# Two transformer layers mixing convolution, differential attention, latent attention and an MLP

A Trainium2 kernel in Tile, and a series of changes to it. Each change is traced through the code, then its result is given.

The kernel keeps 384 tokens feature-major and runs two layers, each made of `mixers` (convolution, differential attention and latent attention, gated and summed) and `mlp`. Weights, except layer 1's modulation weights in `modwT`, stream from one packed DRAM array as pieces keyed in `WOFF`; `split` turns each piece that is not a modulation piece into a high and a low part, and `passes` multiplies them in three matmuls that accumulate in PSUM. Modulation vectors live in `modT`: layer 0's come from `mod_unit` on the tensor engine, layer 1's from `mod_block` on the vector engine, which is interleaved with layer 0's `mlp`. The parts are Python generators that are advanced in turn, which fixes the program order. Tiles take slots from tagged pools, and the recorded dependencies between reads and writes order the engines.

## The inputs

The reference program's inputs, by name, type and shape:

~~~text
x_prompt: float32 [1, 128, 1024]
x_sample: float32 [1, 256, 1024]
cache_diff_k: float32 [1, 2, 128, 4, 128]
cache_diff_v: float32 [1, 2, 128, 4, 128]
cache_mla_ckv: float32 [1, 2, 128, 256]
cache_mla_kpe: float32 [1, 2, 128, 32]
c: float32 [1, 1024]
c_ctx: float32 [1024]
mod_w: float32 [2, 1024, 6144]
mod_b: float32 [2, 6144]
norm1_g: float32 [2, 1024]
w_in: float32 [2, 1024, 6304]
conv_dw: float32 [2, 31, 512]
conv_b: float32 [2, 512]
conv_norm_g: float32 [2, 512]
w_conv_out: float32 [2, 512, 1024]
diff_q_norm: float32 [2, 64]
diff_k_norm: float32 [2, 64]
diff_lambda: float32 [2, 4, 64]
diff_subln: float32 [2, 128]
w_diff_out: float32 [2, 512, 1024]
mla_q_a_norm: float32 [2, 384]
mla_kv_a_norm: float32 [2, 256]
w_uq: float32 [2, 384, 768]
w_ukv: float32 [2, 256, 1024]
mla_q_norm: float32 [2, 96]
mla_k_norm: float32 [2, 96]
w_mla_out: float32 [2, 512, 1024]
w_out: float32 [2, 1024, 1024]
norm2_g: float32 [2, 1024]
w_up: float32 [2, 1024, 4096]
w_down: float32 [2, 4096, 1024]
~~~

## The kernel

This version passes the check below. Parts that the changes do not touch are left out, as marked.

~~~python
import math
from contextlib import ExitStack
import numpy as np
import concourse.bacc as bacc
import concourse.bass as bass
import concourse.tile as tile
from concourse import mybir
from concourse.bass_utils import run_bass_kernel_spmd
from concourse.masks import make_identity
F32 = mybir.dt.float32
F32R = mybir.dt.float32r
I32 = mybir.dt.int32
BF16 = mybir.dt.bfloat16
AF = mybir.ActivationFunctionType
ALU = mybir.AluOpType
AX = mybir.AxisListType
PSUM = bass.MemoryType.PSUM
P = 128
D = 1024
KD = 8
L = 2
NP = 128
NS = 256
T = NP + NS
NT = 3
NK = 512
CB = 4
CK = 31
PAD = 15
UW = PAD + NP + PAD + NS + PAD
ZW = UW - 2 * PAD
ZSEG = ((0, 0, NP), (NP + PAD, NP, NS))
ZTOK = (0, NP + PAD, 2 * NP + PAD)
DH = 4
MH = 8
FB = 32
EPS = 1e-6
GRID_W = 64
SEGS = ((0, NP, 0), (NP, T, 1))
PV = {}
_o = 0
for _n, _w in (("n1", 8), ("n2", 8), ("modb", 48), ("cb", CB), ("cg", CB), ("dw", CB * CK),
               ("qa", 3), ("kva", 2), ("dq", 1), ("sub", 1), ("mq", 1), ("mk", 1)):
    PV[_n] = (_o, _o + _w)
    _o += _w
PVW = _o
ROW = {}
_o = 0
for _n, _w in (("dq", 64), ("dk", 64), ("mqt", 32), ("mkt", 32), ("lam", 256)):
    ROW[_n] = (_o, _o + _w)
    _o += _w
ROWW = _o
RT = {"dc": (0, 64), "dsn": (64, 128), "mc": (128, 160), "msn": (160, 192)}
RTW = 192
AB = 3
MODS = ((0, 1), (2, 5), (3, 4))
def weight_pieces():
    out = []
    def add(key, name, l, nkb, cols, per):
        for i, k0 in enumerate(range(0, nkb, per)):
            out.append(((l, *key, i), name, l, range(k0, min(k0 + per, nkb)), cols))
    def r(a, n):
        return list(range(a, a + n))
    def mod(l, s):
        for p in range(KD):
            add(("mod", s, p), "mod_w", l, KD, r(1024 * MODS[s][0] + P * p, P) + r(1024 * MODS[s][1] + P * p, P), 4)
    mod(0, 0)
    for l in range(L):
        for i in range(1 if l == 0 else AB):
            add(("u", i), "w_in", l, KD, r(512 + P * i, P) + r(P * i, P), 4)
        for c in range(2):
            for i in range(3):
                add(("qkv", i, c), "w_in", l, KD, r(1024 + 512 * i + 256 * c, 256), 4)
        add(("c", 0), "w_in", l, KD, r(2560, 256), 4)
        add(("c", 1), "w_in", l, KD, r(2816, 256), 4)
        add(("c", 2), "w_in", l, KD, r(3072, 160), 4)
        for i in range(1 if l == 0 else AB, 4):
            add(("u", i), "w_in", l, KD, r(512 + P * i, P) + r(P * i, P), 4)
        for g in range(2):
            add(("uq", g), "w_uq", l, 3, r(384 * g, 384), 2)
            add(("ukv", g), "w_ukv", l, 2, r(512 * g, 512), 2)
            for i in range(4):
                add(("g", 1 + g, i), "w_in", l, KD, r(3232 + 1024 * (1 + g) + 256 * i, 256), 4)
            for i in range(4):
                n, w = (("od", "w_diff_out"), ("om", "w_mla_out"))[g]
                add((n, i), w, l, 4, r(256 * i, 256), 4)
        if l == 0:
            mod(0, 2)
            mod(0, 1)
        for i in range(4):
            add(("g", 0, i), "w_in", l, KD, r(3232 + 256 * i, 256), 4)
            add(("oc", i), "w_conv_out", l, 4, r(256 * i, 256), 4)
        for i in range(4):
            add(("wo", i), "w_out", l, KD, r(256 * i, 256), 4)
        for f in range(2):
            for i in range(8):
                add(("up", f, i), "w_up", l, KD, r(2048 * f + 256 * i, 256), 4)
            for i in range(4):
                for j, k0 in enumerate(range(16 * f, 16 * f + 16, 4)):
                    out.append(((l, "dn", f, i, j), "w_down", l, range(k0, k0 + 4), r(256 * i, 256)))
    return out
PIECES = weight_pieces()
WOFF = {}
_o = 0
for _k, _n, _l, _kb, _c in PIECES:
    WOFF[_k] = (_o, len(_kb), len(_c))
    _o += P * len(_kb) * len(_c)
WLEN = _o
PIECE = 1024
W = {"qT": 12, "kT": 20, "s0": 4, "s": 5, "t": 4, "od": 8, "mq": 10, "mk": 10, "ms": 7.5, "mt": 1.7, "bc": 8}
ENGINES = {mybir.EngineType.PE, mybir.EngineType.Activation, mybir.EngineType.DVE}
SLOT = {"z": 400, "tmp": 400, "tmpA": 400, "x": 388}
AHEAD = 400
SLOTS = {"h": 16, "z": 5, "ot": 3, "o": 12, "cq": 10, "G": 16, "tmp": 3, "tmpA": 2, "e": 3, "eT": 2, "x": 16}
PBANKS = {"mm": 3, "sc": 2, "tw": 1, "ta": 1, "av": 1}
TE = T + 2
class Body:
    def __init__(self, ctx, tc, t):
# ... lines 119 to 121 left out
        self.n = 0
        self.todo, self.flags, self.pre = [], set(), {}
        self.cp = ctx.enter_context(tc.tile_pool(name="cp", bufs=1))
        self.wp = ctx.enter_context(tc.tile_pool(name="wp", bufs=1))
        self.hp = ctx.enter_context(tc.tile_pool(name="hp", bufs=1))
        self.dp = ctx.enter_context(tc.tile_pool(name="dp", bufs=1, space=bass.MemoryType.DRAM))
        self.ps = ctx.enter_context(tc.tile_pool(name="ps", bufs=1, space=PSUM))
    def nm(self, s):
        self.n += 1
        return f"{s}_{self.n}"
    def tl(self, pool, shape, tag, bufs=1, dt=F32):
        return pool.tile(shape, dt, tag=tag, name=self.nm(tag), bufs=bufs)
    def slot(self, tag, w=T, dt=F32):
        t = (self.xp if tag == "x" else self.hp).tile([P, SLOT.get(tag, T)], dt, tag=tag, name=self.nm(tag), bufs=SLOTS[tag])
        return t[:, :w]
    def psum(self, tag):
        return self.ps.tile([P, 512], F32, tag=tag, name=self.nm(tag),
                            bufs=PBANKS[tag])
    def raw(self, key, pool=None):
        off, nk, nc_ = WOFF[key]
        w = self.tl(pool or self.wp, [P, PIECE], "wr", 8 if pool else 4)
        with self.tc.high_priority(AHEAD):
            self.nc.sync.dma_start(
                out=w[:, : nk * nc_],
                in_=self.t["wts"][off : off + P * nk * nc_].rearrange("(p n) -> p n", p=P),
            )
        return w, nk, nc_
    def piece(self, key):
        if key in self.pre:
            return self.pre.pop(key)
        return self.split(self.raw(key))
    def split(self, raw):
        w, nk, nc_ = raw
        n = nk * nc_
        hi = self.tl(self.wp, [P, PIECE], "wh", 4, F32R)
        lo = self.tl(self.wp, [P, PIECE], "wl", 3, F32R)
        with self.tc.high_priority(AHEAD):
            self.A.copy(hi[:, :n], w[:, :n])
            self.V.tensor_tensor(lo[:, :n], w[:, :n], hi[:, :n].bitcast(F32), ALU.subtract)
        return (hi[:, :n].rearrange("p (k c) -> p k c", k=nk),
                lo[:, :n].rearrange("p (k c) -> p k c", k=nk))
    def passes(self, ps, ah, al, bh, bl, start, stop):
        self.E.matmul(ps, ah, bh, start=start, stop=False)
        self.E.matmul(ps, ah, bl, start=False, stop=False)
        self.E.matmul(ps, al, bh, start=False, stop=stop)
    def fm(self, pss, keys, act, n=T, cols=((0, P), (P, 2 * P)), first=True, last=True, k_outer=False):
        k0, nk = 0, len(act)
        for key in keys:
# ... lines 170 to 192 left out
    def after(self, n, f):
        self.todo.append([n, f])
# ... lines 195 to 199 left out
    def weave(self, main, *sides):
        st = [[g, 0, None] for g in sides]
        def step(e):
            if e[2] and e[2] not in self.flags:
                return False
# ... lines 205 to 236 left out
    def rsqrt(self, v, n):
        V = self.V
        h = self.tl(self.hp, [P, 48], "nwh", 2, I32)[:, :n]
        y = self.tl(self.hp, [P, 48], "nwy", 4)[:, :n]
        a = self.tl(self.hp, [P, 48], "nwa", 2)[:, :n]
        V.tensor_scalar(h, v.bitcast(I32), 1, None, op0=ALU.logical_shift_right)
        V.tensor_scalar(y.bitcast(I32), h, -1, 0x5F3759DF, op0=ALU.mult, op1=ALU.add)
        for _ in range(3):
            V.tensor_tensor(a, y, y, ALU.mult)
            V.scalar_tensor_tensor(a, a, -0.5, v, ALU.mult, ALU.mult)
            V.scalar_tensor_tensor(y, a, 1.5, y, ALU.add, ALU.mult)
        return y
    def rstd_bc(self, acc, toks):
        V = self.V
        st = self.psum("tw")
        for i, o in enumerate(toks):
            self.E.matmul(st[:, i : i + 1], acc[:, o : o + P], self.ones[:, :1], start=True, stop=True)
        v = self.tl(self.hp, [P, 4], "nwv", 2)
        V.tensor_scalar(v[:, :NT], st[:, :NT], EPS, None, op0=ALU.add)
        y = self.rsqrt(v[:, :NT], NT)
        dg = self.slot("tmp")
        for i in range(NT):
            V.tensor_scalar(dg[:, i * P : (i + 1) * P], self.ident, y[:, i : i + 1], None, op0=ALU.mult)
        yield W["bc"]
        bc = self.psum("tw")
        self.E.matmul(bc[:, :T], self.ones, dg, start=True, stop=True)
        yield 1
        return bc
    def square_acc(self, acc, src, scale, first, w=T, tag="tmp"):
        if first:
            self.A.activation(acc[:, :w], src, AF.Square, scale=scale)
        else:
            s = self.slot(tag, ZW)
            self.A.activation(s[:, :w], src, AF.Square, scale=scale)
            self.V.tensor_tensor(acc[:, :w], acc[:, :w], s[:, :w], ALU.add)
    def hl(self, tag="h", w=T):
        return self.slot(tag, w, F32R), self.slot(tag, w, F32R)
    def mod_unit(self, l, s, p, pool=None):
        V, E = self.V, self.E
        ps = self.psum("mm")
        for h in range(2):
            w, _, n = self.raw((l, "mod", s, p, h), pool)
            for j in range(4):
                E.matmul(ps[32 * j : 32 * j + 32, :256], self.cond[:, 4 * h + j, :], w[:, j * 256 : j * 256 + 256],
                         start=h == 0, stop=h == 1, tile_position=(0, 32 * j))
        m = self.tl(pool, [P, 256], "m", 5) if pool else self.slot("tmpA", 256)
        self.A.copy(m, ps[:, :256])
        def rest():
            pt = self.psum("tw")
            for i in range(2):
                E.matmul(pt[:, 2 * i : 2 * i + 2], m[:, i * P : i * P + P], self.sel, start=True, stop=True)
            for i in range(2):
                b = 8 * MODS[s][i] + p
                V.tensor_scalar(self.modT[l][:, b, :], pt[:, 2 * i : 2 * i + 2],
                                self.pv[l][:, PV["modb"][0] + b : PV["modb"][0] + b + 1], None, op0=ALU.add)
        if pool:
            return rest
        self.after(4, rest)
    def mod_block(self, l, b):
        V = self.V
        w = self.tl(self.xp, [P, D], "wm", 2)
        with self.tc.high_priority(AHEAD):
            self.nc.sync.dma_start(out=w, in_=self.t["modwT"][l - 1, b * P : b * P + P, :])
        for c in range(2):
            j = self.tl(self.xp, [P, D], "wj", 1, BF16)
            V.scalar_tensor_tensor(j, w, 1.0, self.srow[:, c, :], ALU.mult, ALU.mult,
                                   accum_out=self.modT[l][:, b, c : c + 1])
        V.tensor_scalar(self.modT[l][:, b, :], self.modT[l][:, b, :],
                        self.pv[l][:, PV["modb"][0] + b : PV["modb"][0] + b + 1], None, op0=ALU.add)
    def scale_vec(self, l, blk, gname):
        a = self.tl(self.cp, [P, KD, 2], "scv", 2)
        g = self.pv[l][:, PV[gname][0] : PV[gname][1]]
        self.V.scalar_tensor_tensor(a, self.modT[l][:, blk : blk + KD, :], 1.0,
                                    g.unsqueeze(2).to_broadcast([P, KD, 2]), ALU.add, ALU.mult)
        return a
    def norm_consts(self, l, gname, sh, sc):
        self.na = self.scale_vec(l, sc, gname)
        self.nb = self.modT[l][:, sh : sh + KD, :]
    def ahead(self, b):
        V, A = self.V, self.A
# ... lines 317 to 323 left out
        return hi, lo
    def norm_block(self, b, bc):
        g = self.norm_steps(b, bc)
        next(g)
        return next(g)
    def norm_steps(self, b, bc):
        hi, lo = self.hl()
        t = self.slot("tmpA")
# ... lines 332 to 339 left out
        yield hi, lo
    def rstd_sb(self, ahead=AHEAD):
        r = self.slot("G")
        with self.tc.high_priority(ahead):
            bc = self.finish(self.rstd_bc(self.acc, (0, P, 2 * P)))
            self.A.copy(r, bc[:, :T])
        return r
    def g_tile(self):
        return self.slot("G")
    def residual(self, l, ps, b, gate, ahead, sq):
        x = self.x[b]
        for s, e, c in SEGS:
            self.V.scalar_tensor_tensor(x[:, s:e], ps[:, s:e], self.modT[l][:, gate + b, c : c + 1],
                                        x[:, s:e], ALU.mult, ALU.add)
        if ahead:
            self.ah.append(self.ahead(b))
        if sq:
            if b == 0:
                self.acc = self.slot("z", ZW)
            self.square_acc(self.acc, x, 1.0 / 32.0, b == 0)
    def setup(self):
        nc, t, V = self.nc, self.t, self.V
        sp = ExitStack()
        self.sp = sp.enter_context(self.tc.tile_pool(name="sp", bufs=1))
        self.sp_close = sp.close
        craw = self.tl(self.cp, [P, KD, 2], "craw")
        self.cond = self.tl(self.cp, [P, KD, 32], "cond")
        th = self.tl(self.cp, [P, KD, 2], "cth")
        with self.tc.high_priority(1 << 16):
            nc.scalar.dma_start(out=craw, in_=t["cond"])
            V.memset(self.cond, 0.0)
            self.A.activation(th, craw, AF.Tanh, scale=0.5)
            V.tensor_scalar(th, th, 0.5, 0.5, op0=ALU.mult, op1=ALU.add)
            V.tensor_tensor(self.cond[:, :, 0:2], th, craw, ALU.mult)
        self.pv, self.modT = [], []
        for l in range(L):
            pv = self.tl(self.cp, [P, PVW], f"pv{l}")
            nc.gpsimd.dma_start(out=pv, in_=t["pv"][l])
            self.pv.append(pv)
            self.modT.append(self.tl(self.cp, [P, 48, 2], f"modT{l}"))
        self.x = [self.slot("G") for _ in range(KD)]
        self.xd = self.dp.tile([P, KD, T], F32, name="xd")
        self.ident = self.tl(self.cp, [P, P], "ident")
        make_identity(nc, self.ident)
        self.sel = self.tl(self.cp, [P, 2], "sel")
        V.tensor_reduce(self.sel, self.ident.rearrange("p (j c) -> p c j", j=4)[:, 0:2, :], AX.X, ALU.add)
        self.ones = self.tl(self.cp, [P, P], "ones")
        V.memset(self.ones, 1.0)
        self.rt = self.tl(self.cp, [P, 2, RTW], "rt")
        nc.gpsimd.dma_start(out=self.rt, in_=t["rope"])
        self.u = self.tl(self.cp, [P, CB, UW], "u")
        V.memset(self.u, 0.0)
    def cond_rows(self):
        self.srow = self.tl(self.xp, [P, 2, D], "srow")
        self.nc.gpsimd.dma_start(out=self.srow, in_=self.t["condrow"].partition_broadcast(P))
        for c in range(2):
            for i in range(0, D, 256):
                th = self.slot("tmp", 256)
                v = self.srow[:, c, i : i + 256]
                self.A.activation(th, v, AF.Tanh, scale=0.5)
# ... lines 400 to 406 left out
        def r(n):
            return row[:, ROW[n][0] : ROW[n][1]]
# ... lines 409 to 445 left out
    def rope(self, x, tab, n, w):
        V = self.V
# ... lines 448 to 451 left out
        for i in range(2):
# ... lines 453 to 458 left out
            V.tensor_tensor(x[:, i], x[:, i], tm, ALU.add)
    def sumsq(self, dst, src, scale, n, d, tag="tmp"):
        s = self.slot(tag, ZW)[:, : n * d].rearrange("p (n d) -> p n d", d=d)
        self.A.activation(s, src, AF.Square, scale=scale)
        self.V.tensor_reduce(dst, s, AX.X, ALU.add)
    def qkv(self, l, h, c):
# ... lines 465 to 470 left out
        for i in range(3):
# ... lines 472 to 494 left out
            else:
                xf = xs.rearrange("p t (n d) -> p (t n) d", d=64)
                V.tensor_tensor(xf, xf, y.unsqueeze(2).to_broadcast([P, NT * 4, 64]), ALU.mult)
                dk = self.rowt[:, ROW["dk"][0] : ROW["dk"][1]]
                V.tensor_tensor(x4[:, 0], x4[:, 0], dk.unsqueeze(1).to_broadcast([P, 4, 64]), ALU.mult)
                self.nc.scalar.dma_start(out=t["nk"][l][:, cs], in_=xs[:, 0, :])
                self.rope(x4[:, 1:3], self.tab["dk"], 4, 64)
            d["qk"[i]] = xs
            self.flags.add(f"{'qk'[i]}{c}")
    def qkv_T(self, l, c):
        A, E = self.A, self.E
        d = self.d[c]
        for i in range(2):
            yield f"{'qk'[i]}{c}"
            yield W["qT"] if i == 0 else W["kT"]
            if i == 0:
                dst = d["qT"] = self.tl(self.ap, [P, 2, T], "qT", 3)
            else:
                dst = d["kT"] = self.tl(self.ap, [P, 2, NK], "kT", 3)
                self.nc.gpsimd.dma_start(out=dst[:, :, T:], in_=self.t["ckT"][l][:, 2 * c : 2 * c + 2, :])
            xs = d["qk"[i]]
            for hh in range(2):
                pt = self.psum("tw")
                for j in range(NT):
                    E.transpose(pt[:, j * P : j * P + P], xs[:, j, hh * P : hh * P + P], self.ident)
                if i == 0:
                    a, b = PV["dq"]
                    A.activation(dst[:, hh, 0:P], pt[:, 0:P], AF.Identity, scale=self.pv[l][:, a:b])
                    A.copy(dst[:, hh, P:T], pt[:, P:T])
                else:
# ... lines 525 to 527 left out
    def cproj(self, l, h):
        V, A = self.V, self.A
# ... lines 530 to 555 left out
    def cproj_norms(self, l):
# ... lines 557 to 560 left out
        for i in range(NT):
            E.matmul(st[:, i : i + 1], self.accq[:, i * P : i * P + P], self.ones[:, :1], start=True, stop=True)
        self.cqe = self.tl(self.ap, [P, NT], "cqe", 1)
        V.tensor_scalar(self.cqe, st[:, :NT], EPS, EPS, op0=ALU.add, op1=ALU.mult)
        self.flags.add("cqe")
        yield 2
        bc = yield from self.rstd_bc(self.acck, (0, P, 2 * P))
        cc = self.slot("tmp", 256).rearrange("p (b t) -> p b t", b=2)
        self.nc.sync.dma_start(out=cc, in_=t["cckvT"][l])
        ch = self.tl(self.ap, [P, 2, P], "cch", 1, F32R)
        cl = self.tl(self.ap, [P, 2, P], "ccl", 1, F32R)
        A.copy(ch, cc)
        V.tensor_tensor(cl, cc, ch.bitcast(F32), ALU.subtract)
        self.ckc = [(ch[:, b, :], cl[:, b, :]) for b in range(2)]
        self.ckv = []
        for b in range(2):
            x = self.hold[b]
            g = self.pv[l][:, PV["kva"][0] + b : PV["kva"][0] + b + 1]
            V.scalar_tensor_tensor(x, x, g, bc[:, :T], ALU.mult, ALU.mult)
            self.nc.scalar.dma_start(out=t["nckv"][l][:, b, :], in_=x[:, 0:P])
            hi = self.slot("cq", T, F32R)
            lo = self.slot("cq", T, F32R)
            A.copy(hi, x)
            V.tensor_tensor(lo, x, hi.bitcast(F32), ALU.subtract)
            self.ckv.append((hi, lo))
        yield 4
        pt = self.psum("tw")
        for i in range(NT):
            E.transpose(pt[:, i * P : i * P + 96], self.kx[0:96, i * P : i * P + P], self.ident[0:96, 0:96])
        kss = self.tl(self.ap, [P, 4], "kss", 1)
        pe = self.tl(self.ap, [P, 4, 32], "pe", 1)
        self.nc.sync.dma_start(out=pe[:, 3, :], in_=t["cpe"][l])
        V.tensor_copy(pe[:, 0:3, :], pt[:, :T].rearrange("p (t d) -> p t d", t=NT)[:, :, 64:96])
        self.nc.scalar.dma_start(out=t["npe"][l], in_=pe[:, 0, :])
        sq = self.slot("tmp", P).rearrange("p (t d) -> p t d", t=4)
        V.tensor_tensor(sq, pe, pe, ALU.mult)
        V.tensor_reduce(kss, sq, AX.X, ALU.add)
        V.tensor_scalar(kss, kss, 1.0 / 96.0, EPS, op0=ALU.mult, op1=ALU.add)
        mkt = self.rowt[:, ROW["mkt"][0] : ROW["mkt"][1]]
        pg = self.tl(self.ap, [P, 4, 32], "peg", 1)
        for i in (0, 3):
            V.tensor_tensor(pg[:, i, :], pe[:, i, :], mkt, ALU.mult)
        V.tensor_copy(pg[:, 1:3, :], pe[:, 1:3, :])
        self.rope(pg[:, 1:3, :].unsqueeze(2), self.tab["mkt"], 1, 32)
        self.kpe, self.kss = pg, kss
        self.flags.add("ckv")
    def softmax2(self, q, k, tt, k0, n, scale, s1):
        V, A, E = self.V, self.A, self.E
# ... lines 609 to 632 left out
    def weightsT(self, e, n):
        pt = self.psum("ta")
        for j in range(0, n, P):
            self.E.transpose(pt[:, j : j + P], e[:, j : j + P], self.ident)
        eT = self.slot("eT")
        self.A.copy(eT[:, :n], pt[:, :n])
        return eT
    def to_fm(self, o, gain):
        V, A, E = self.V, self.A, self.E
        pt = self.psum("ta")
        for tt in range(NT):
            E.transpose(pt[:, tt * P : tt * P + P], o[:, tt, :], self.ident)
        hi = self.slot("o", T, F32R)
        lo = self.slot("o", T, F32R)
        if gain is None:
            A.copy(hi, pt[:, :T])
            V.tensor_tensor(lo, pt[:, :T], hi.bitcast(F32), ALU.subtract)
        else:
            A.activation(hi, pt[:, :T], AF.Identity, scale=gain)
            V.scalar_tensor_tensor(lo, pt[:, :T], gain, hi.bitcast(F32), ALU.mult, ALU.subtract)
        return hi, lo
    def diff_attention(self, c):
        V, A, E = self.V, self.A, self.E
# ... lines 656 to 661 left out
        def scores(tt, hd):
            k0, n = (0, P) if tt == 0 else (P, T)
            if hd == 0:
                st[tt] = self.tl(self.ap, [P, 2, 2], "s1", 2)
            s1 = st[tt]
            r = [slice(64 * i, 64 * i + 64) for i in range(2)]
            es = self.softmax2([qT[r[i], hd, :] for i in range(2)], [kT[r[i], hd, :] for i in range(2)],
                               tt, k0, n, qsc[:, 4 * tt + 2 * hd : 4 * tt + 2 * hd + 2], s1[:, hd, :])
            ra = self.tl(self.ap, [P, 1], "ra", 2)
            V.reciprocal(ra, s1[:, hd, 1:2])
            V.scalar_tensor_tensor(ra, ra, s1[:, hd, 0:1], self.neglam, ALU.mult, ALU.mult)
            V.scalar_tensor_tensor(es[0][:, :n], es[1][:, :n], ra, es[0][:, :n], ALU.mult, ALU.add)
            return es[0]
        e = scores(*units[0])
        yield W["s0"]
        for i, (tt, hd) in enumerate(units):
            nxt = scores(*units[i + 1]) if i + 1 < len(units) else None
            yield W["s"]
            k0, n = (0, P) if tt == 0 else (P, T)
            wT = self.weightsT(e, n)
            yield W["t"]
            if hd == 0:
                av = self.psum("av")
            for j in range(n // P):
                E.matmul(av[:, hd * P : hd * P + P], wT[:, j * P : j * P + P],
                         v[:, k0 // P + j, hd * P : hd * P + P], start=j == 0, stop=j == n // P - 1)
            e = nxt
            if hd == 0:
                continue
            s1 = st[tt]
            ms = self.tl(self.ap, [P, 2], "oms", 2)
            a3 = av[:, :256].rearrange("p (h e) -> p h e", h=2)
            self.sumsq(ms, a3, P ** -0.5, 2, P, "tmpA")
            q = self.tl(self.ap, [P, 2], "oss", 2)
            V.scalar_tensor_tensor(q, s1[:, :, 0], EPS, s1[:, :, 0], ALU.mult, ALU.mult)
            V.tensor_tensor(ms, ms, q, ALU.add)
            y = self.rsqrt(ms, 2)
            for k in range(2):
                V.tensor_scalar(o[k][:, tt, :], a3[:, k, :], y[:, k : k + 1], None, op0=ALU.mult)
        yield W["od"]
        for k in range(2):
            self.od.append(self.to_fm(o[k], self.sub))
            yield 2
        self.flags.add(f"od{c}")
    def mla_q(self, l, g):
        V, A = self.V, self.A
        if g == 1:
            yield "mkT0"
        xs = self.tl(self.ap, [P, NT, 384], "tok", 2)
        ss = self.tl(self.ap, [P, NT * 4], "ss", 2)
        pss = [self.psum("mm") for _ in range(NT)]
        yield from self.tm(pss, 384, [(l, "uq", g, 0), (l, "uq", g, 1)], [self.tok(self.cq, tt) for tt in range(NT)])
        yield "cqe"
        for tt, ps in enumerate(pss):
            A.copy(xs[:, tt, :], ps[:, :384])
            s4 = ss[:, 4 * tt : 4 * tt + 4]
            self.sumsq(s4, xs[:, tt, :].rearrange("p (n d) -> p n d", d=96), 96 ** -0.5, 4, 96)
            V.tensor_scalar(s4, s4, self.cqe[:, tt : tt + 1], None, op0=ALU.add)
        x4 = xs.rearrange("p t (n d) -> p t n d", d=96)
        mqt = self.rowt[:, ROW["mqt"][0] : ROW["mqt"][1]]
        V.tensor_tensor(x4[:, 0, :, 64:96], x4[:, 0, :, 64:96], mqt.unsqueeze(1).to_broadcast([P, 4, 32]), ALU.mult)
        self.rope(x4[:, 1:3, :, 64:96], self.tab["mqt"], 4, 32)
        y = self.rsqrt(ss, NT * 4)
        qsc = self.tl(self.ap, [P, NT * 4], "qsc", 3)
        V.tensor_scalar(qsc, y, 96 ** -0.5, None, op0=ALU.mult)
        self.m[g].update(x4=x4, qsc=qsc)
        self.flags.add(f"mq{g}")
    def mla_kv(self, l, g):
        V, A = self.V, self.A
        yield "ckv"
        hi, lo = self.piece((l, "ukv", g, 0))
        vm = self.tl(self.ap, [P, 4, 256], "v", 3)
        ks = []
        for pr in range(2):
            if pr == 1:
                yield f"mqT{g}"
            kr = self.tl(self.ap, [P, 2, 4, 96], "tok", 2)
            ss = self.tl(self.ap, [P, 8], "kmss", 2)
            for i in range(2):
                tt = 2 * pr + i
                ps = self.psum("mm")
                act = self.tok(self.ckv, tt) if tt < NT else self.ckc
                for k in range(2):
                    self.passes(ps, *act[k], hi[:, k, :], lo[:, k, :], k == 0, k == 1)
                    yield 1.3
                p4 = ps.rearrange("p (n d) -> p n d", d=128)
                A.copy(kr[:, i, :, 0:64], p4[:, :, 0:64])
                A.copy(vm[:, tt, :].rearrange("p (n d) -> p n d", d=64), p4[:, :, 64:128])
                s4 = ss[:, 4 * i : 4 * i + 4]
                self.sumsq(s4, kr[:, i, :, 0:64], 96 ** -0.5, 4, 64)
                V.tensor_scalar(s4, s4, self.kss[:, tt : tt + 1], None, op0=ALU.add)
            y = self.rsqrt(ss, 8)
            k8 = kr.rearrange("p i n d -> p (i n) d")
            V.tensor_tensor(k8[:, :, 0:64], k8[:, :, 0:64], y.unsqueeze(2).to_broadcast([P, 8, 64]), ALU.mult)
            V.tensor_tensor(kr[:, :, :, 64:96], self.kpe[:, 2 * pr : 2 * pr + 2, :].unsqueeze(2).to_broadcast([P, 2, 4, 32]),
                            y.rearrange("p (i n) -> p i n", i=2).unsqueeze(3).to_broadcast([P, 2, 4, 32]), ALU.mult)
            ks.append(kr)
        self.m[g].update(ks=ks, vm=vm)
        self.flags.add(f"mk{g}")
    def mla_T(self, l, g):
        A, E = self.A, self.E
        m = self.m[g]
        yield f"mq{g}"
        if g == 1:
            yield "m0"
        yield W["mq"]
        qs = [self.tl(self.ap, [P, 2, T], "qT", 3) for _ in range(2)]
        for hh in range(4):
            pt = self.psum("tw")
            for tt in range(NT):
                E.transpose(pt[0:96, tt * P : tt * P + P], m["x4"][:, tt, hh, :], self.ident)
            A.activation(qs[hh // 2][0:96, hh % 2, :], pt[0:96, :T], AF.Identity,
                         scale=self.pv[l][0:96, PV["mq"][0] : PV["mq"][1]])
            if hh < 3:
                yield 2
        self.flags.add(f"mqT{g}")
        yield f"mk{g}"
        yield W["mk"]
        m["pairs"] = []
        for pr in range(2):
            kT = self.tl(self.ap, [P, 2, NK], "kT", 3)
            for i in range(2):
                hh = 2 * pr + i
                pt = self.psum("tw")
                for tt in range(4):
                    E.transpose(pt[0:96, tt * P : tt * P + P], m["ks"][tt // 2][:, tt % 2, hh, :], self.ident)
                A.activation(kT[0:96, i, :], pt[0:96, :], AF.Identity,
                             scale=self.pv[l][0:96, PV["mk"][0] : PV["mk"][1]])
                yield 2
            m["pairs"].append((qs[pr], kT))
        self.flags.add(f"mkT{g}")
    def mla_attention(self, g):
        V, A, E = self.V, self.A, self.E
        yield f"mkT{g}"
        pairs, vm, qsc = (self.m[g][n] for n in ("pairs", "vm", "qsc"))
        for pr, (qT, kT) in enumerate(pairs):
            o = self.slot("ot").rearrange("p (t e) -> p t e", t=NT)
            for tt in range(NT):
                k0, n = (0, P) if tt == 0 else (P, T)
                s1 = self.tl(self.ap, [P, 2], "ms1", 2)
                es = self.softmax2([qT[0:96, i, :] for i in range(2)], [kT[0:96, i, :] for i in range(2)],
                                   tt, k0, n, qsc[:, 4 * tt + 2 * pr : 4 * tt + 2 * pr + 2], s1)
                yield W["ms"]
                eT = []
                for i in range(2):
                    eT.append(self.weightsT(es[i], n))
                    yield W["mt"]
                av = self.psum("av")
                for i in range(2):
                    hv = (2 * pr + i) * 64
                    for j in range(n // P):
                        E.matmul(av[:, i * 64 : i * 64 + 64], eT[i][:, j * P : j * P + P],
                                 vm[:, k0 // P + j, hv : hv + 64], start=j == 0, stop=j == n // P - 1)
                r = self.tl(self.ap, [P, 2], "mr", 2)
                V.reciprocal(r, s1)
                V.tensor_tensor(o[:, tt, :].rearrange("p (h e) -> p h e", h=2),
                                av[:, :P].rearrange("p (h e) -> p h e", h=2),
                                r.unsqueeze(2).to_broadcast([P, 2, 64]), ALU.mult)
            yield 2
            if g == 1:
# ... lines 822 to 826 left out
    def conv_in(self, l, b, act, rstd=None):
        V, A = self.V, self.A
        n = T if rstd is None else TE
        tag = "sc" if rstd is not None and b == 1 else "mm"
        pg, pa = self.psum(tag), self.psum(tag)
        yield from self.fm((pg, pa), [(l, "u", b, 0), (l, "u", b, 1)], act, n, k_outer=l + b == 0)
        th = self.slot("tmp")
        if rstd is None:
            A.activation(th, pg[:, :T], AF.Tanh, scale=0.5)
        else:
            bias = self.tl(self.cp, [P, 4], "ubias")
            V.tensor_scalar(bias[:, 0:2], pg[:, T:TE], 0.5, None, op0=ALU.mult)
            V.tensor_tensor(th, pg[:, :T], rstd, ALU.mult)
            for s, e, c in SEGS:
                A.activation(th[:, s:e], th[:, s:e], AF.Tanh, scale=0.5, bias=bias[:, c : c + 1])
        if rstd is not None:
            V.tensor_copy(bias[:, 2:4], pa[:, T:TE])
            V.tensor_scalar(th, th, 1.0, None, op0=ALU.add)
            av = self.slot("tmp")
            V.tensor_tensor(av, pa[:, :T], rstd, ALU.mult)
        for (z0, s, n), (_, _, c) in zip(ZSEG, SEGS):
            u = self.u[:, b, PAD + z0 : PAD + z0 + n]
            if rstd is None:
                V.scalar_tensor_tensor(u, th[:, s : s + n], 1.0, pa[:, s : s + n], ALU.add, ALU.mult)
            else:
                V.scalar_tensor_tensor(u, av[:, s : s + n], bias[:, 2 + c : 3 + c], th[:, s : s + n], ALU.add, ALU.mult)
# ... lines 853 to 864 left out
    def conv_norm(self):
        V, A = self.V, self.A
# ... lines 867 to 883 left out
    def gate(self, l, br, i, h):
        out = []
        pss = [self.psum("mm") for _ in range(2)]
        yield from self.fm(pss, [(l, "g", br, i, 0), (l, "g", br, i, 1)], h)
        for ps in pss:
            g = self.g_tile()
            self.A.activation(g, ps[:, :T], AF.Tanh, scale=0.5)
            out.append(g)
        return out
    def branch_out(self, l, key, i, o, gate, m):
        V = self.V
# ... lines 895 to 902 left out
    def first_norm(self):
# ... lines 904 to 907 left out
        def rest(b):
            rests[b]()
            g = PV["n1"][0] + b
            V.tensor_scalar(na[:, b, :], m[:, 8 + b, :], 1.0, self.pv[0][:, g : g + 1], op0=ALU.add, op1=ALU.mult)
# ... lines 912 to 918 left out
        def conv(n):
            for _ in range(n):
                next(cv)
        cv = self.conv_in(0, 0, h)
        with self.tc.manual_schedule(engines=ENGINES):
            for b in range(KD):
                if b == 2:
                    self.acc = self.slot("z", ZW)
                    for k in range(KD):
                        with self.tc.high_priority(AHEAD):
                            self.nc.sync.dma_start(out=self.x[k], in_=self.t["xT"][:, k, :])
                        self.square_acc(self.acc, self.x[k], 1.0 / 32.0, k == 0)
                if b == 5:
                    raws = [self.raw((0, "u", 0, k)) for k in range(2)]
                if b == 6:
                    for k in range(2):
                        self.pre[0, "u", 0, k] = self.split(raws[k])
                rests.append(self.mod_unit(0, 0, b, self.sp))
                if b == 3:
                    rs = self.rstd_bc(self.acc, (0, P, 2 * P))
# ... lines 939 to 956 left out
    def mixers(self, l):
# ... lines 958 to 967 left out
        self.ap = ap.enter_context(self.tc.tile_pool(name=f"ap{l}", bufs=1))
# ... lines 969 to 975 left out
        self.xp = self.xs.enter_context(self.tc.tile_pool(name=f"xp{l}", bufs=1))
# ... lines 977 to 980 left out
        for i in range(4):
            gc = yield from self.gate(l, 0, i, h)
            yield from self.branch_out(l, "oc", i, self.oc, gc, m)
            for b in (2 * i, 2 * i + 1):
                hi, lo = self.hl()
                self.A.activation(hi, m[b], AF.Copy, scale=0.5)
                self.V.scalar_tensor_tensor(lo, m[b], 0.5, hi.bitcast(F32), ALU.mult, ALU.subtract)
                out.append((hi, lo))
                x = self.slot("G")
                self.nc.gpsimd.dma_start(out=x, in_=self.t["xT"][:, b, :] if l == 0 else self.xd[:, b, :])
                self.x.append(x)
        for i in range(4):
            pss = [self.psum("sc" if i % 2 else "mm") for _ in range(2)]
            yield from self.fm(pss, [(l, "wo", i, 0), (l, "wo", i, 1)], out)
            for j, ps in enumerate(pss):
                self.residual(l, ps, 2 * i + j, 16, True, True)
    def dense(self, l, h, m):
        units = [(s, p) for s in (2, 1) for p in range(KD)] if l == 0 else []
        def unit(n):
            for _ in range(n):
                if units:
                    self.mod_unit(0, *units.pop(0))
                    yield 4
        yield from self.qkv(l, h, 0)
        yield from self.qkv(l, h, 1)
        yield from self.cproj(l, h)
        todo = list(range(1 if l == 0 else AB, CB))
        yield from self.conv_in(l, todo.pop(0), h)
        yield from unit(1)
        yield from self.mla_q(l, 0)
        for b in todo:
            yield from self.conv_in(l, b, h)
            yield from unit(1)
        if l == 0:
            yield from self.mla_kv(l, 0)
        for i in range(4):
            m += yield from self.gate(l, 1, i, h)
            yield from unit(1)
            if l > 0 and i == 0:
                yield from self.mla_kv(l, 0)
            if i == (1 if l == 0 else 2):
                yield from self.mla_q(l, 1)
            if i == (2 if l == 0 else 3):
                yield from self.mla_kv(l, 1)
        yield "od1"
        for i in range(4):
            yield from self.branch_out(l, "od", i, self.od, m[2 * i : 2 * i + 2], None)
            yield from unit(1)
        self.flags.add("od")
        gm = []
        for i in range(4):
            gm += yield from self.gate(l, 2, i, h)
            yield from unit(1)
        yield "om1"
        self.conv(l)
        for i in range(4):
            yield from self.branch_out(l, "om", i, self.om, gm[2 * i : 2 * i + 2], m)
            if i == 0:
                self.flags.add("z")
            yield from unit(1)
        yield from unit(len(units))
        yield "oc"
# ... lines 1043 to 1053 left out
            yield from self.mla_attention(g)
    def mlp(self, l):
        V, A = self.V, self.A
        rstd = self.rstd_sb()
        act = self.ah
        last = l + 1 == L
        todo = [] if last else [*range(16), *range(24, 40), *range(16, 24), *range(40, 48)]
        def mod(n):
            for _ in range(n):
                if todo:
                    self.mod_block(l + 1, todo.pop(0))
        for f in range(2):
            fs = []
            for i in range(8):
                pss = [self.psum("sc" if i % 2 else "mm") for _ in range(2)]
                yield from self.fm(pss, [(l, "up", f, i, 0), (l, "up", f, i, 1)], act, TE)
                for ps in pss:
                    r = self.slot("tmp", TE)
                    V.tensor_copy(r[:, T:TE], ps[:, T:TE])
                    V.tensor_tensor(r[:, :T], ps[:, :T], rstd, ALU.mult)
# ... lines 1074 to 1080 left out
                mod(1)
            if f == 1 and not last:
                self.norm_consts(l + 1, "n1", 0, 8)
                self.ah = []
            for i in range(4):
                pp = [self.psum("mm" if i % 2 == 0 else "sc") for _ in range(2)]
                yield from self.fm(pp, [(l, "dn", f, i, j) for j in range(4)], fs)
                for j in range(2):
                    b = 2 * i + j
                    with self.tc.high_priority(2000):
                        self.residual(l, pp[j], b, 40, *[f == 1 and not last] * 2)
                    if f == 1:
                        dst = self.t["yT"] if last else self.xd
                        self.nc.scalar.dma_start(out=dst[:, b, :], in_=self.x[b])
                    mod(2)
    def run(self):
        self.setup()
        for l in range(L):
            if l > 0:
                self.layer_consts(l)
            self.finish(self.mixers(l))
            self.finish(self.mlp(l))
        self.xs.close()
def blocks(a, n):
    return np.ascontiguousarray(np.moveaxis(a.reshape(*a.shape[:-1], n, P), -1, 0))
def rope_tables():
    out = np.zeros((P, 2, RTW), np.float32)
    tok = np.arange(NS)
    pos = np.stack([tok // GRID_W, tok % GRID_W], 1).astype(np.float32)
    for w, cn, sn in ((64, "dc", "dsn"), (32, "mc", "msn")):
# ... lines 1111 to 1119 left out
def arrays(i):
    f = {k: np.asarray(v) for k, v in i.items()}
    a = {}
    wts = np.empty(WLEN, np.float32)
    for key, name, l, kb, cols in PIECES:
        off, nk, nc_ = WOFF[key]
        w = f[name][l][kb[0] * P : (kb[-1] + 1) * P, :]
        c = np.asarray(cols)
        cuts = np.split(c, np.where(np.diff(c) != 1)[0] + 1)
        w = np.concatenate([w[:, q[0] : q[-1] + 1] for q in cuts], 1)
        wts[off : off + P * nk * nc_] = w.reshape(nk, P, nc_).transpose(1, 0, 2).reshape(-1)
    a["wts"] = wts
    x = np.concatenate([f["x_prompt"][0], f["x_sample"][0]], 0)
    a["xT"] = np.ascontiguousarray(x.reshape(T, KD, P).transpose(2, 1, 0))
    cond = np.stack([f["c_ctx"], f["c"][0]], 0)
    a["condrow"] = np.ascontiguousarray(cond)
    a["modwT"] = np.ascontiguousarray(f["mod_w"][1:].transpose(0, 2, 1))
    a["cond"] = np.ascontiguousarray(cond.reshape(2, KD, P).transpose(2, 1, 0))
    pv = np.ones((L, P, PVW), np.float32)
    row = np.empty((L, ROWW), np.float32)
    for l in range(L):
        def put(n, v):
            pv[l, : v.shape[0], PV[n][0] : PV[n][1]] = v
        put("n1", blocks(f["norm1_g"][l], KD))
        put("n2", blocks(f["norm2_g"][l], KD))
        put("modb", blocks(f["mod_b"][l], 48))
        put("cb", blocks(f["conv_b"][l], CB))
        put("cg", blocks(f["conv_norm_g"][l], CB))
# ... lines 1148 to 1165 left out
OUTS = {"yT": (P, KD, T), "nk": (L, P, 512), "nv": (L, P, 512), "nckv": (L, P, 2, P), "npe": (L, P, 32)}
def kernel(**inputs):
    nc = bacc.Bacc("TRN2", target_bir_lowering=False, num_devices=1, dynamic_dma_scratch_size=2048)
    arr = arrays(inputs)
    t = {n: nc.dram_tensor(n, a.shape, mybir.dt.from_np(a.dtype), kind="ExternalInput").ap() for n, a in arr.items()}
    for n, s in OUTS.items():
        t[n] = nc.dram_tensor(n, s, F32, kind="ExternalOutput").ap()
# ... lines 1173 to 1180 left out
~~~

## The check

Each version is built for the chip and then run in the instruction-level simulator with its race detector on. The run must end, and the outputs must be finite and agree with the reference within bounds. A version can fail by a data race (a PSUM bank conflict among them), a semaphore race, a deadlock, NaN or inf, wrong values, a read of memory that it has not written, or a refusal by the build. The simulator fills memory that was never written with NaN and refuses most reads of bytes that still belong to an earlier tile. Tile gives a tile its slot at its first write; tiles of one tag take their slots in the order in which the code first writes them, while other ready work may be reordered; a deadlock over slots is found when the kernel is built.

## Change 1, to the kernel above

~~~diff
--- before.py
+++ after.py
@@ -53,7 +53,7 @@
 RT = {"dc": (0, 64), "dsn": (64, 128), "mc": (128, 160), "msn": (160, 192)}
 RTW = 192
 AB = 3
-MODS = ((0, 1), (2, 5), (3, 4))
+MODS = ((0, 1, 8, 8), (2, 2, 1, 4), (3, 1, 8, 8))
 def weight_pieces():
     out = []
     def add(key, name, l, nkb, cols, per):
@@ -62,8 +62,9 @@
     def r(a, n):
         return list(range(a, a + n))
     def mod(l, s):
-        for p in range(KD):
-            add(("mod", s, p), "mod_w", l, KD, r(1024 * MODS[s][0] + P * p, P) + r(1024 * MODS[s][1] + P * p, P), 4)
+        for p in range(MODS[s][3]):
+            a = MODS[s][0] * D + MODS[s][1] * p * P
+            add(("mod", s, p), "mod_w", l, KD, r(a, P) + r(a + MODS[s][2] * P, P), 4)
     mod(0, 0)
     for l in range(L):
         for i in range(1 if l == 0 else AB):
@@ -271,6 +272,10 @@
             self.V.tensor_tensor(acc[:, :w], acc[:, :w], s[:, :w], ALU.add)
     def hl(self, tag="h", w=T):
         return self.slot(tag, w, F32R), self.slot(tag, w, F32R)
+    @staticmethod
+    def mod_cols(s, p):
+        a, d = MODS[s][0] * KD + MODS[s][1] * p, MODS[s][2]
+        return slice(a, a + d + 1, d)
     def mod_unit(self, l, s, p, pool=None):
         V, E = self.V, self.E
         ps = self.psum("mm")
@@ -284,11 +289,13 @@
         def rest():
             pt = self.psum("tw")
             for i in range(2):
-                E.matmul(pt[:, 2 * i : 2 * i + 2], m[:, i * P : i * P + P], self.sel, start=True, stop=True)
-            for i in range(2):
-                b = 8 * MODS[s][i] + p
-                V.tensor_scalar(self.modT[l][:, b, :], pt[:, 2 * i : 2 * i + 2],
-                                self.pv[l][:, PV["modb"][0] + b : PV["modb"][0] + b + 1], None, op0=ALU.add)
+                E.transpose(pt[:, i * P : i * P + P], m[:, i * P : i * P + P], self.ident)
+            t = self.tl(self.cp, [P, 2, 2], "modt", 2)
+            V.tensor_reduce(t, pt[:, : 2 * P].rearrange("p (i j c) -> p i c j", i=2, j=4)[:, :, 0:2, :], AX.X, ALU.add)
+            b = self.mod_cols(s, p)
+            o = PV["modb"][0]
+            V.tensor_tensor(self.modT[l][:, b, :], t, self.pv[l][:, o + b.start : o + b.stop : b.step]
+                            .unsqueeze(2).to_broadcast([P, 2, 2]), ALU.add)
         if pool:
             return rest
         self.after(4, rest)
@@ -296,7 +303,7 @@
         V = self.V
         w = self.tl(self.xp, [P, D], "wm", 2)
         with self.tc.high_priority(AHEAD):
-            self.nc.sync.dma_start(out=w, in_=self.t["modwT"][l - 1, b * P : b * P + P, :])
+            self.nc.sync.dma_start(out=w, in_=self.t["modwT"][l, b * P : b * P + P, :])
         for c in range(2):
             j = self.tl(self.xp, [P, D], "wj", 1, BF16)
             V.scalar_tensor_tensor(j, w, 1.0, self.srow[:, c, :], ALU.mult, ALU.mult,
@@ -381,8 +388,6 @@
         self.xd = self.dp.tile([P, KD, T], F32, name="xd")
         self.ident = self.tl(self.cp, [P, P], "ident")
         make_identity(nc, self.ident)
-        self.sel = self.tl(self.cp, [P, 2], "sel")
-        V.tensor_reduce(self.sel, self.ident.rearrange("p (j c) -> p c j", j=4)[:, 0:2, :], AX.X, ALU.add)
         self.ones = self.tl(self.cp, [P, P], "ones")
         V.memset(self.ones, 1.0)
         self.rt = self.tl(self.cp, [P, 2, RTW], "rt")
@@ -995,7 +1000,7 @@
             for j, ps in enumerate(pss):
                 self.residual(l, ps, 2 * i + j, 16, True, True)
     def dense(self, l, h, m):
-        units = [(s, p) for s in (2, 1) for p in range(KD)] if l == 0 else []
+        units = [(s, p) for s in (2, 1) for p in range(MODS[s][3])] if l == 0 else []
         def unit(n):
             for _ in range(n):
                 if units:
@@ -1057,11 +1062,12 @@
         rstd = self.rstd_sb()
         act = self.ah
         last = l + 1 == L
-        todo = [] if last else [*range(16), *range(24, 40), *range(16, 24), *range(40, 48)]
+        todo = [] if last else [(l, b) for b in range(40, 48)] + [
+            (l + 1, b) for b in (*range(16), *range(24, 40), *range(16, 24), *range(40, 48))]
         def mod(n):
             for _ in range(n):
                 if todo:
-                    self.mod_block(l + 1, todo.pop(0))
+                    self.mod_block(*todo.pop(0))
         for f in range(2):
             fs = []
             for i in range(8):
@@ -1133,7 +1139,7 @@
     a["xT"] = np.ascontiguousarray(x.reshape(T, KD, P).transpose(2, 1, 0))
     cond = np.stack([f["c_ctx"], f["c"][0]], 0)
     a["condrow"] = np.ascontiguousarray(cond)
-    a["modwT"] = np.ascontiguousarray(f["mod_w"][1:].transpose(0, 2, 1))
+    a["modwT"] = np.ascontiguousarray(f["mod_w"].transpose(0, 2, 1))
     a["cond"] = np.ascontiguousarray(cond.reshape(2, KD, P).transpose(2, 1, 0))
     pv = np.ones((L, P, PVW), np.float32)
     row = np.empty((L, ROWW), np.float32)
~~~

The change regroups the layer 0 modulation units through a four-field `MODS`, replaces the `self.sel` matmuls with transposes and a reduce, and moves blocks 40–47 of layer 0 into `mlp`. Two things are to be checked: whether `mod_cols` names the blocks whose columns `weight_pieces` packs for each unit, and whether the `mod` calls in `mlp` empty `todo` before `self.modT[1]` is read.

`weight_pieces` starts unit `p` at column `a = MODS[s][0] * D + MODS[s][1] * p * P`. As `D` is eight times `P`, that is block `8 * MODS[s][0] + MODS[s][1] * p`, and the second range lies `MODS[s][2]` blocks further on. `mod_cols` forms the same pair: `p` and `p + 8` for group 0, `16 + 2p` and `17 + 2p` for the four units of group 1, `24 + p` and `32 + p` for group 2. Packing and naming agree, and blocks 0–39 of layer 0 are covered.

`todo` holds 8 + 48 = 56 entries. Each pass of `f` makes eight `mod(1)` calls and eight `mod(2)` calls, 24 pops, so both passes pop 48. Eight go to layer 0 and 40 to layer 1: blocks 0–15, 24–39 and 16–23. Entries `(1, 40)` to `(1, 47)` stay in the list.

For layer 1 the `units` list in `dense` is `[]`, and so is `todo` in `mlp(1)`. `setup` allocates `modT1` without filling it. In `mlp(1)` the first `residual` with gate 40 reads `self.modT[l][:, gate + b, c : c + 1]` at block 40, which is unwritten SBUF.

Verdict: it reads memory that it has not written, or goes out of bounds.

Result: the version read memory that it had not written, or went out of bounds.

~~~text
RuntimeError: Attempt to read data for sbuf tensor modT1_7_85 (id: 12) accessed memory that's uninitialized
~~~

## Change 2, to the kernel above

~~~diff
--- before.py
+++ after.py
@@ -53,7 +53,7 @@
 RT = {"dc": (0, 64), "dsn": (64, 128), "mc": (128, 160), "msn": (160, 192)}
 RTW = 192
 AB = 3
-MODS = ((0, 1), (2, 5), (3, 4))
+MODS = ((0, 1, 8, 8), (2, 2, 1, 4), (3, 1, 8, 8))
 def weight_pieces():
     out = []
     def add(key, name, l, nkb, cols, per):
@@ -62,8 +62,9 @@
     def r(a, n):
         return list(range(a, a + n))
     def mod(l, s):
-        for p in range(KD):
-            add(("mod", s, p), "mod_w", l, KD, r(1024 * MODS[s][0] + P * p, P) + r(1024 * MODS[s][1] + P * p, P), 4)
+        for p in range(MODS[s][3]):
+            a = MODS[s][0] * D + MODS[s][1] * p * P
+            add(("mod", s, p), "mod_w", l, KD, r(a, P) + r(a + MODS[s][2] * P, P), 4)
     mod(0, 0)
     for l in range(L):
         for i in range(1 if l == 0 else AB):
@@ -271,6 +272,10 @@
             self.V.tensor_tensor(acc[:, :w], acc[:, :w], s[:, :w], ALU.add)
     def hl(self, tag="h", w=T):
         return self.slot(tag, w, F32R), self.slot(tag, w, F32R)
+    @staticmethod
+    def mod_cols(s, p):
+        a, d = MODS[s][0] * KD + MODS[s][1] * p, MODS[s][2]
+        return slice(a, a + d + 1, d)
     def mod_unit(self, l, s, p, pool=None):
         V, E = self.V, self.E
         ps = self.psum("mm")
@@ -284,11 +289,13 @@
         def rest():
             pt = self.psum("tw")
             for i in range(2):
-                E.matmul(pt[:, 2 * i : 2 * i + 2], m[:, i * P : i * P + P], self.sel, start=True, stop=True)
-            for i in range(2):
-                b = 8 * MODS[s][i] + p
-                V.tensor_scalar(self.modT[l][:, b, :], pt[:, 2 * i : 2 * i + 2],
-                                self.pv[l][:, PV["modb"][0] + b : PV["modb"][0] + b + 1], None, op0=ALU.add)
+                E.transpose(pt[:, i * P : i * P + P], m[:, i * P : i * P + P], self.ident)
+            t = self.tl(self.cp, [P, 2, 2], "modt", 2)
+            V.tensor_reduce(t, pt[:, : 2 * P].rearrange("p (i j c) -> p i c j", i=2, j=4)[:, :, 0:2, :], AX.X, ALU.add)
+            b = self.mod_cols(s, p)
+            o = PV["modb"][0]
+            V.tensor_tensor(self.modT[l][:, b, :], t, self.pv[l][:, o + b.start : o + b.stop : b.step]
+                            .unsqueeze(2).to_broadcast([P, 2, 2]), ALU.add)
         if pool:
             return rest
         self.after(4, rest)
@@ -296,7 +303,7 @@
         V = self.V
         w = self.tl(self.xp, [P, D], "wm", 2)
         with self.tc.high_priority(AHEAD):
-            self.nc.sync.dma_start(out=w, in_=self.t["modwT"][l - 1, b * P : b * P + P, :])
+            self.nc.sync.dma_start(out=w, in_=self.t["modwT"][l, b * P : b * P + P, :])
         for c in range(2):
             j = self.tl(self.xp, [P, D], "wj", 1, BF16)
             V.scalar_tensor_tensor(j, w, 1.0, self.srow[:, c, :], ALU.mult, ALU.mult,
@@ -381,8 +388,6 @@
         self.xd = self.dp.tile([P, KD, T], F32, name="xd")
         self.ident = self.tl(self.cp, [P, P], "ident")
         make_identity(nc, self.ident)
-        self.sel = self.tl(self.cp, [P, 2], "sel")
-        V.tensor_reduce(self.sel, self.ident.rearrange("p (j c) -> p c j", j=4)[:, 0:2, :], AX.X, ALU.add)
         self.ones = self.tl(self.cp, [P, P], "ones")
         V.memset(self.ones, 1.0)
         self.rt = self.tl(self.cp, [P, 2, RTW], "rt")
@@ -995,7 +1000,7 @@
             for j, ps in enumerate(pss):
                 self.residual(l, ps, 2 * i + j, 16, True, True)
     def dense(self, l, h, m):
-        units = [(s, p) for s in (2, 1) for p in range(KD)] if l == 0 else []
+        units = [(s, p) for s in (2, 1) for p in range(MODS[s][3])] if l == 0 else []
         def unit(n):
             for _ in range(n):
                 if units:
@@ -1057,11 +1062,12 @@
         rstd = self.rstd_sb()
         act = self.ah
         last = l + 1 == L
-        todo = [] if last else [*range(16), *range(24, 40), *range(16, 24), *range(40, 48)]
+        todo = [] if last else [(l, b) for b in range(40, 48)] + [
+            (l + 1, b) for b in (*range(16), *range(24, 40), *range(16, 24), *range(40, 48))]
         def mod(n):
             for _ in range(n):
                 if todo:
-                    self.mod_block(l + 1, todo.pop(0))
+                    self.mod_block(*todo.pop(0))
         for f in range(2):
             fs = []
             for i in range(8):
@@ -1092,7 +1098,7 @@
                     if f == 1:
                         dst = self.t["yT"] if last else self.xd
                         self.nc.scalar.dma_start(out=dst[:, b, :], in_=self.x[b])
-                    mod(2)
+                    mod(3 - f)
     def run(self):
         self.setup()
         for l in range(L):
@@ -1133,7 +1139,7 @@
     a["xT"] = np.ascontiguousarray(x.reshape(T, KD, P).transpose(2, 1, 0))
     cond = np.stack([f["c_ctx"], f["c"][0]], 0)
     a["condrow"] = np.ascontiguousarray(cond)
-    a["modwT"] = np.ascontiguousarray(f["mod_w"][1:].transpose(0, 2, 1))
+    a["modwT"] = np.ascontiguousarray(f["mod_w"].transpose(0, 2, 1))
     a["cond"] = np.ascontiguousarray(cond.reshape(2, KD, P).transpose(2, 1, 0))
     pv = np.ones((L, P, PVW), np.float32)
     row = np.empty((L, ROWW), np.float32)
~~~

The change regroups the modulation units through a four-field `MODS`, reduces transposed rows instead of using `self.sel`, and computes layer 0's blocks 40–47 in `mlp`, with `mod(3 - f)` after each down-projection residual. Two things are to be checked: whether every `self.modT` block in `todo` is written before its first reader, and whether the rearranged `pt` view sums the four partials of each condition.

`todo` holds 56 entries: `(0, 40)` to `(0, 47)`, then layer 1's blocks 0–15, 24–39, 16–23 and 40–47. In pass `f` = 0 the eight `mod(1)` calls pop exactly the layer 0 entries, before the down-projection's `residual` reads gate 40. Eight `mod(3)` calls pop 24 more: blocks 0–15 and 24–31. In pass 1, eight `mod(1)` calls pop 32–39; then `self.norm_consts(l + 1, "n1", 0, 8)` takes 0–15, already written. Eight `mod(2)` calls pop the last 16. That is 32 + 24 = 56, all before layer 1 starts. The recorded dependency keeps `high_priority(2000)` from lifting a read over its write.

In `mod_unit`, row `32 * j + c` of `ps` holds condition `c` summed over K-blocks `j` and `4 + j`. The four groups occupy different quadrants, which the PSUM page of the Trainium skill calls independent.

Transposed, that row becomes column `32 * j + c` of half `i`. The view `p i c j` puts `j` innermost, `0:2` keeps both conditions, and `AX.X` adds four partials into `t`, in the block order of `mod_cols`.

Verdict: it passes the check.

Result: the version passed the check.

## Change 3, on top of change 2

~~~diff
--- before.py
+++ after.py
@@ -62,9 +62,8 @@
     def r(a, n):
         return list(range(a, a + n))
     def mod(l, s):
-        for p in range(MODS[s][3]):
-            a = MODS[s][0] * D + MODS[s][1] * p * P
-            add(("mod", s, p), "mod_w", l, KD, r(a, P) + r(a + MODS[s][2] * P, P), 4)
+        for p in range(KD):
+            add(("mod", s, p), "mod_w", l, KD, r(1024 * MODS[s][0] + P * p, P) + r(1024 * MODS[s][1] + P * p, P), 4)
     mod(0, 0)
     for l in range(L):
         for i in range(1 if l == 0 else AB):
~~~

The change makes `mod` in `weight_pieces` pack `KD` units of two pieces per group again, taking each piece's two column ranges from `MODS[s][0]` and `MODS[s][1]` as indices of 1024-column vectors. Two things are to be checked: whether the columns packed under each `("mod", s, p)` key are those of the blocks that `mod_cols(s, p)` returns, and whether `WOFF` holds every key that `mod_unit` loads, at the shape it expects.

In the version it starts from, `MODS` is `((0, 1, 8, 8), (2, 2, 1, 4), (3, 1, 8, 8))`, and its second field is a step. The new line multiplies that field by 1024. For group 0 this gives blocks `p` and `8 + p`, the same as `mod_cols(0, p)`. For group 1 both ranges start at 2048 + 128p, so a piece holds block `16 + p` twice, while `mod_cols(1, p)` names `16 + 2p` and `17 + 2p`; only block 16 receives its own columns. For group 2 the piece holds blocks `24 + p` and `8 + p`, while `mod_cols` names `24 + p` and `32 + p`.

`WOFF` has keys for eight units per group, two for each unit, and `dense` asks for four of group 1 and eight of group 2. Each piece is four K-blocks by 256 columns; `arrays` cuts where the column numbers jump and joins two runs of 128. Every load therefore finds its key, at the expected shape, over written data.

`mixers(0)` then calls `self.residual(l, ps, 2 * i + j, 16, True, True)`, which scales by blocks 17–23 built from other blocks' weights. The wrong `x` passes through `xd` into layer 1 and into `yT`, so the outputs are finite and wrong.

Verdict: it gives wrong values.

Result: the version gave wrong values.

~~~text
output 0 (1, 128, 1024): relative error 1.205e+00 (under 2e-2 is asked for); farthest at (0, 95, 1006): 183.71917724609375 for -350.6822814941406
output 1 (1, 256, 1024): relative error 1.218e+00 (under 2e-2 is asked for); farthest at (0, 251, 777): -245.05740356445312 for 206.32879638671875
output 2 (1, 2, 128, 4, 128): relative error 8.662e-01 (under 2e-2 is asked for); farthest at (0, 1, 79, 0, 94): 12.68689250946045 for -17.21143341064453
output 3 (1, 2, 128, 4, 128): relative error 8.530e-01 (under 2e-2 is asked for); farthest at (0, 1, 44, 2, 40): 21.9918212890625 for -20.277986526489258
output 4 (1, 2, 128, 256): relative error 8.617e-01 (under 2e-2 is asked for); farthest at (0, 1, 11, 71): -20.536035537719727 for 11.887619018554688
[cut]
~~~
